# A change to a kernel

A Trainium2 kernel in raw Bass. Each change is traced through the code before it is run; then its result is given, and at the end why.

## The inputs

From the reference program:

~~~python
D_MODEL = 1024
BATCH = 1
SEQ = 512
DEPTH = 1
D_MIX = D_MODEL
CONV_CH = D_MIX // 2
CONV_GROUPS = 8
CONV_K = 3
ATT_HEADS = 8
ATT_W = D_MIX - CONV_CH
HEAD_DIM = ATT_W // ATT_HEADS
Q_BLOCK = 128
PROJ_COLS = 3 * CONV_CH + 3 * ATT_W + ATT_HEADS
PEER_HEADS = 8
N_KEYS = 128
N_EXPERTS = N_KEYS * N_KEYS
PEER_TOPK = 16
D_KEY = 256
TOKEN_CHUNK = 128
EPS = 1e-6
kernel_name = "hymba_conv_fox_peer_adaln_block"
_drawn_inputs = setup_inputs
def setup_inputs(seed: int = 0) -> dict:
    key = jax.random.key(seed)
    ks = jax.random.split(key, 17)
    nrm = jax.random.normal
    f32 = jnp.float32
    return {
        "x": nrm(ks[0], (BATCH, SEQ, D_MODEL), f32),
        "c": nrm(ks[1], (BATCH, D_MODEL), f32),
        "w_ada": nrm(ks[2], (DEPTH, D_MODEL, 6 * D_MODEL), f32) * (0.5 * D_MODEL ** -0.5),
        "b_ada": 0.01 * nrm(ks[3], (DEPTH, 6 * D_MODEL), f32),
        "norm1_g": 1.0 + 0.02 * nrm(ks[4], (DEPTH, D_MODEL), f32),
        "w_in": nrm(ks[5], (DEPTH, D_MODEL, PROJ_COLS), f32) * D_MODEL ** -0.5,
        "b_fgate": jax.random.uniform(ks[6], (DEPTH, ATT_HEADS), f32, 1.0, 4.0),
        "conv_w": nrm(ks[7], (DEPTH, CONV_K, CONV_CH), f32) * CONV_K ** -0.5,
        "q_norm_g": 1.0 + 0.02 * nrm(ks[8], (DEPTH, HEAD_DIM), f32),
        "k_norm_g": 1.0 + 0.02 * nrm(ks[9], (DEPTH, HEAD_DIM), f32),
        "w_out": nrm(ks[10], (DEPTH, D_MIX, D_MODEL), f32) * D_MIX ** -0.5,
        "norm2_g": 1.0 + 0.02 * nrm(ks[11], (DEPTH, D_MODEL), f32),
        "w_peer_q": nrm(ks[12], (DEPTH, D_MODEL, PEER_HEADS * D_KEY), f32) * D_MODEL ** -0.5,
        "sub_keys_1": nrm(ks[13], (DEPTH, N_KEYS, D_KEY // 2), f32) * (D_KEY // 2) ** -0.5,
        "sub_keys_2": nrm(ks[14], (DEPTH, N_KEYS, D_KEY // 2), f32) * (D_KEY // 2) ** -0.5,
        "expert_u": nrm(ks[15], (DEPTH, N_EXPERTS, D_MODEL), f32) * D_MODEL ** -0.5,
        "expert_v": nrm(ks[16], (DEPTH, N_EXPERTS, D_MODEL), f32) * 0.5,
    }
def setup_inputs(seed=0):
    import zlib
    import numpy as np
    out = dict(_drawn_inputs(seed))
    spreads = {}
    factors = {'b_ada': 3.659,
     'norm1_g': 4.715,
     'q_norm_g': 64.0,
     'k_norm_g': 64.0,
     'norm2_g': 39.632,
     'b_fgate': 16.799}
    for name, (base, spread) in spreads.items():
        noise = np.random.default_rng([zlib.crc32(name.encode()), seed]).standard_normal(out[name].shape)
        drawn = base * np.exp(spread * noise) if base else spread * noise
        out[name] = __import__('jax').numpy.asarray(drawn.astype(out[name].dtype))
    for name, factor in factors.items():
        out[name] = (out[name] * factor).astype(out[name].dtype)
    return out
~~~

## The kernel

This version passes the check below. Parts that the changes do not touch are left out, as marked.

~~~python
from contextlib import ExitStack
import concourse.bass as bass
from concourse import mybir
F32 = mybir.dt.float32
F32R = mybir.dt.float32r
BF16 = mybir.dt.bfloat16
U32 = mybir.dt.uint32
ALU = mybir.AluOpType
ACT = mybir.ActivationFunctionType
AX = mybir.AxisListType
P = 128
D = 1024
T = 512
DK = D // P
TT = T // P
HEADS = 8
HD = 64
CT = 4
# ... lines 19 to 22 left out
LOWEST = -3.0e38
MASKED = -1.0e30
RING = 4
LINE = 1024
AREA = 107 * 1024 + 256
C_V, C_Q, C_CONV, C_OUT, C_PEER, C_U, C_E = 0, 4, 12, 24, 32, 48, 176
ADA = 48
LATE_PARTS = (2, 4, 5, 3)
HEAD_TILES = (0, 3, 3, 2, 3, 3, 2, 3)
OUT_TILES = (2, 2, 2, 2, 2, 2, 1, 0)
# ... lines 33 to 35 left out
QW = D // QUARTERS
# ... lines 37 to 42 left out
HALF = T // 2
PAIR = TT // 2
ROWS = 8
SPLIT = D // 2
COEFS = 4
# ... lines 48 to 61 left out
DECAY_RING = 3
SM_C, SM_BADA, SM_G1, SM_G2, SM_CW, SM_GQ, SM_GK, SM_BF = 0, 8, 56, 64, 72, 84, 85, 86
SM_N = SM_BF + 1
def build(nc, x_t, small, w_fg, sub_keys, w_ada, w_front, out_t):
# ... lines 66 to 68 left out
    with ExitStack() as ctx:
        def sb(name, shape, dt):
            return ctx.enter_context(nc.sbuf_tensor(name, shape, dt))
        def sem(name):
            return ctx.enter_context(nc.semaphore(name))
        mod = sb("mod", [P, ADA], F32)
        stat = sb("stat", [P, 2, 4, TT], F32)
# ... lines 76 to 81 left out
        identb = sb("identb", [P, P], BF16)
        maskb = sb("maskb", [P, P], BF16)
# ... lines 84 to 87 left out
        ahi = sb("ahi", [P, DK, T], F32R)
        alo = sb("alo", [P, DK, T], F32R)
# ... lines 90 to 94 left out
        gqs = sb("gqs", [P, 1], F32)
# ... lines 96 to 98 left out
        def at(name, kib, shape, dt):
            n = 4 if dt != BF16 else 2
            for d in shape[1:]:
                n *= d
            assert area + kib * 1024 + n <= area + AREA, (name, area, kib, n)
            return nc.alloc_sbuf_tensor_at(name, shape, dt, offset=int(area + kib * 1024))
        ada1 = at("ada1", 0, [P, 2 * DK, D], F32)
        adasum1 = at("adasum1", 66, [P, QUARTERS, 2 * QW], F32)
        wfg = at("wfg", 60, [P, D], F32)
        wfg_hi = at("wfg_hi", 0, [P, D], F32R)
        wfg_lo = at("wfg_lo", 4, [P, D], F32R)
        fz = at("fz", 56, [HEADS, 6, T], F32)
        qsq_hi = at("qsq_hi", 8, [P, 2, T], F32R)
        qsq_lo = at("qsq_lo", 12, [P, 2, T], F32R)
# ... lines 113 to 119 stand in the diff
                 for b in range(2)]
        probs_t = [[at(f"probs_t{b}_{k}", (66 + (0, 2, 3.5, 4.5)[k], (14, 77, 30, 78.5)[k])[b], [P, T - k * P], F32)
                    for k in range(TT)] for b in range(2)]
        decay = at("decay", 71, [P, DECAY_RING, T], F32)
        zbuf = at("zbuf", 79, [P, T + 2], F32)
        neg_f = at("neg_f", 68, [HEADS, T], F32)
# ... lines 126 to 133 left out
        diag = at("diag", 62, [P, TT, P], F32)
# ... lines 135 to 144 left out
        top_v = at("top_v", 30, [P, TT, 2 * PH, TOPK], F32)
        top_i = at("top_i", 34, [P, TT, 2 * PH, TOPK], U32)
# ... lines 147 to 157 left out
        esum = at("esum", 101.5, [P, 2, TT * PH], F32)
# ... lines 159 to 181 left out
        root = sb("root", [P, 2, TT], F32)
        ps = ctx.enter_context(nc.psum_tensor("ps", [P, 8, 512], F32))
# ... lines 184 to 187 left out
        norm_sums = ps[:, 2, 0:TT]
# ... lines 189 to 203 left out
        sums = [ps[:, 4:6, :].rearrange("p b n -> p (b n)"), ps[:, 7, :]]
# ... lines 205 to 209 left out
        def dense_turned(pair):
            return ps[:, 2 * (pair % 2) + pair // 2, :]
        raw_loaded = [sem(f"raw_loaded{s}") for s in range(RING)]
        hi_ready = sem("hi_ready")
        lo_ready = sem("lo_ready")
        chunk_used = sem("chunk_used")
# ... lines 216 to 221 stand in the diff
        silu_ready = sem("silu_ready")
        ada1_in = [sem(f"ada1_in{k}") for k in range(2 * DK)]
        ada1_summed = sem("ada1_summed")
        ada1_done = sem("ada1_done")
        ada2_in = [sem(f"ada2_in{k}") for k in range(ADA_RING)]
        ada2_used = sem("ada2_used")
# ... lines 228 to 245 left out
        alo_first_ready = sem("alo_first_ready")
        alo_ready = sem("alo_ready")
        wfg_hi_ready = sem("wfg_hi_ready")
        wfg_lo_ready = sem("wfg_lo_ready")
        v_taken = sem("v_taken")
        fg_done = sem("fg_done")
# ... lines 252 to 258 stand in the diff
        head_ones_ready = sem("head_ones_ready")
        qss_ready = sem("qss_ready")
        qstd_ready = sem("qstd_ready")
        qk_ready = sem("qk_ready")
        decay_stored = sem("decay_stored")
        decay_in = [sem(f"decay_in{d}") for d in range(DECAY_RING)]
        logits_done = sem("logits_done")
        logits_taken = sem("logits_taken")
        max_ready = sem("max_ready")
        exp_ready = sem("exp_ready")
        probs_ready = sem("probs_ready")
        pt_done = sem("pt_done")
# ... lines 271 to 314 left out
        turned = sem("turned")
        out_done = sem("out_done")
        dense_done = sem("dense_done")
        dense_taken = [sem(f"dense_taken{t}") for t in range(PAIR)]
        out_ready = sem("out_ready")
        stored = sem("stored")
# ... lines 321 to 327 stand in the diff
        def chunks_to_take(h):
            return [before - 1] if h == 0 else step_chunks(h - 1)
        def head_tiles(h):
            return range(sum(HEAD_TILES[:h]), sum(HEAD_TILES[:h + 1]))
        def out_tiles(j):
            first = sum(HEAD_TILES) + sum(OUT_TILES[:j])
            return range(first, first + OUT_TILES[j])
        def lo_parts(n, k):
            return (alo_first_ready, alo_ready)[n], k + 1
        def conv_bank(n):
            return (6, 5)[n] if n < before else n % 2
        def conv_taken(n):
            return ((cgate_ready, z_ready, yconv_ready)[n % 3], n // 3 + 1)
# ... lines 341 to 350 left out
        def _(sp):
            def load(c, slot, lo_before):
                if lo_before is not None:
                    sp.wait_ge(lo_ready, lo_before)
                sp.dma_start(raw[:, slot, :], w_front[c]).then_inc(raw_loaded[slot], 16)
            def load_slab(g, j, slot, lo_before):
                sp.wait_ge(lo_ready, lo_before)
                some = w_front[bass.ds(g * RING + C_U, RING), :, 2 * j * P:2 * (j + 1) * P]
                sp.dma_start(raw[:, slot, :].rearrange("p (c n) -> p c n", c=RING), some.rearrange("c p n -> p c n"))\
                  .then_inc(raw_loaded[slot], 16)
            def load_again(e, s):
                if isinstance(e, int) and e < POOL_LO + RING:
                    sp.wait_ge(lo_ready, C_E + e - RING + 1)
                else:
                    sp.wait_ge(u_lo_ready, e - (POOL_LO + RING - 1))
                sp.dma_start(raw[:, s % RING, :], w_front[C_U + e]).then_inc(raw_loaded[s % RING], 16)
            def values_load(e, s):
                if not isinstance(e, int) or e >= RING:
                    if not whole(e - RING):
                        sp.wait_ge(values_ready, halves_left(e - RING))
                    sp.wait_ge(value_lo_ready, e - (RING - 1))
                sp.dma_start(values_in[:, s % RING, :], w_front[C_E + e]).then_inc(values_loaded[s % RING], 16)
            def load_front(c):
                load(c, c % RING, c - RING + 1 if c >= RING else None)
            sp.dma_start(sm[:, :], small).then_inc(small_in, 16)
            for half in range(2):
                some = slice(half * DK // 2, (half + 1) * DK // 2)
                sp.dma_start(xt[:, some, :], x_t[:, some, :]).then_inc(x_in[half], 16)
            def ada_rows(k, part):
                return w_ada[k * P:(k + 1) * P, part * D:(part + 1) * D]
            for q in range(QUARTERS):
                for j in range(DK // 2):
                    for part in range(2):
                        first = part * D + q * QW
                        some = w_ada[2 * j * P:(2 * j + 2) * P, first:first + QW].rearrange("(k p) c -> p k c", k=2)
                        sp.dma_start(ada_pair(q, j)[:, :, part, :], some).then_inc(ada1_in[q * DK // 2 + j], 16)
                load_front(q)
            for c in range(RING, 2 * RING - 1):
                load_front(c)
# ... lines 390 to 399 stand in the diff
                if c == C_Q + RING + 4:
                    sp.wait_ge(neg_f_ready, 1)
                    sp.dma_start(decay_dram, neg_f[:, :]).then_inc(decay_stored, 16)
            sp.wait_ge(decay_stored, 16)
            for h in range(DECAY_RING):
                decay_load(h)
            sp.wait_ge(qk_ready, 2 * CT)
            def ada_load(a):
                if a >= ADA_RING:
                    sp.wait_ge(ada2_used, a - ADA_RING + 1)
                sp.dma_start(ada2[:, a % ADA_RING, :], ada_rows(a % DK, LATE_PARTS[a // DK]))\
                  .then_inc(ada2_in[a % ADA_RING], 16)
            for h in range(HEADS):
                tiles = head_tiles(h)
                if 1 <= h <= HEADS - DECAY_RING:
                    decay_load(h + DECAY_RING - 1)
                for a in tiles[:ADA_RING]:
                    ada_load(a)
                for n in step_chunks(h):
                    load_front(C_CONV + n + RING)
# ... lines 420 to 429 left out
            def u_step(e, q, s, again=None):
# ... lines 431 to 434 left out
                if s == RING - 1:
                    for t in range(PAIR):
                        sp.wait_ge(gelu_done, e + 2 + t)
                        sp.dma_start(gelu_dram[t, :, q, :], gelus[t]).then_inc(gelu_stored[t], 16)
            def gate_store(b, buf):
                sp.wait_ge(scat_added, 8 * b + 10)
# ... lines 441 to 452 left out
            def gate_load(g, buf):
                sp.dma_start(gates[:, buf, :, :], gate_dram[g]).then_inc(gate_in[buf], 16)
            for e in range(U_C, NK):
                u_step(e, e // RING, e % RING, again=e - (NK - 7) if e >= NK - 7 else None)
                if e == U_C + 10:
                    for b in range(2):
                        sp.wait_ge(gate_stored[b], 16 * (BLOCKS // 2 + 1))
# ... lines 460 to 463 left out
            def v_step(e, s, chunk=True, values=True, group=None):
# ... lines 465 to 468 left out
                if group is not None:
                    sp.wait_ge(prod_ready, e + 1)
# ... lines 471 to 475 left out
            for n, j in enumerate(DENSE_ORDER):
                sp.wait_ge(out_ready, DK + n + 1)
                sp.dma_start(out_t[j * P:(j + 1) * P, :], xt[:, j, :]).then_inc(stored, 16)
            sp.wait_ge(stored, 16 * DK)
        @block.gpsimd
        def _(pool):
            g = nc.gpsimd
            g.memset(ones[:, :], 1.0).then_inc(consts, 1)
            g.memset(ident[:, :], 0.0).then_inc(consts, 1)
            g.memset(identb[:, :], 0.0).then_inc(consts, 1)
            g.memset(head_ones[:, :], 0.0).then_inc(consts, 1)
            g.memset(maskb[:, :], 0.0).then_inc(consts, 1)
            g.memset(zbuf[:, 0:2], 0.0).then_inc(consts, 1)
            g.iota(iota_key[:, :], [[1, NK]], base=0, channel_multiplier=0,
                   allow_small_or_imprecise_dtypes=True).then_inc(consts, 1)
            g.iota(iota_slot[:, :], [[1, TOPK]], base=0, channel_multiplier=0,
                   allow_small_or_imprecise_dtypes=True).then_inc(consts, 1)
            pool.wait_ge(consts, 8)
            g.affine_select(out=ident[:, :], in_=ident[:, :], compare_op=ALU.not_equal, fill=1.0, base=0,
                            pattern=[[-1, P]], channel_multiplier=1).then_inc(consts, 1)
            g.affine_select(out=identb[:, :], in_=identb[:, :], compare_op=ALU.not_equal, fill=1.0, base=0,
                            pattern=[[-1, P]], channel_multiplier=1).then_inc(consts, 1)
            g.affine_select(out=maskb[:, :], in_=maskb[:, :], compare_op=ALU.is_ge, fill=MASKED, base=0,
                            pattern=[[-1, P]], channel_multiplier=1).then_inc(consts, 1)
            for b in range(P // HD):
                part = slice(b * HD, (b + 1) * HD)
                pool.wait_ge(consts, 11 + b)
                g.memset(head_ones[part, part], 1.0).then_inc(consts, 1)
            def lo_part(c, s):
                pool.wait_ge(hi_ready, c + 1)
                g.tensor_tensor(wlo[:, s, :], raw[:, s, :], whi[:, s, :].bitcast(F32), ALU.subtract)\
                 .then_inc(lo_ready, 1)
            pool.wait_ge(consts, 13)
# ... lines 509 to 511 left out
            for i in range(PAIRS_ON_DVE, DK // 2):
                pool.wait_ge(sq_ready, 2 * i + 2)
                first, second = (squares[2 * i + n][:, :] for n in range(2))
                g.tensor_tensor(first, first, second, ALU.add).then_inc(sq_paired_pool, 1)
            for c in range(RING):
# ... lines 517 to 519 left out
                for k in range(2 * c + SCALED_FIRST, min(2 * c + SCALED_FIRST + 2, DK)):
                    g.tensor_tensor(scaled[k][:, :], xt[:, k, :], rstd[:, :], ALU.mult).then_inc(scaled_pool_ready, 1)
                for k in (2 * c, 2 * c + 1):
                    pool.wait_ge(hfull_ready, k + 1)
                    g.tensor_tensor(alo[:, k, :], hfull[:, k % 2, :], ahi[:, k, :].bitcast(F32), ALU.subtract)\
                     .then_inc(alo_first_ready, 1)
            for c in range(RING, 2 * RING):
                lo_part(c, c % RING)
# ... lines 528 to 539 stand in the diff
            def fetch_row(m):
                n, t, slot = m // PAIR, m % PAIR, m % ROWS
                if m >= ROWS:
                    pool.wait_ge(row_added, m - ROWS + 1)
                g.indirect_dma_start(rows[slot][:, :], None, w_front.rearrange("c p n -> (c p) n"),
                                     bass.IndirectOffsetOnAxis(row_at[:, t * P + n:t * P + n + 1], 0))\
# ... lines 546 to 568 left out
        def _(act):
            a = nc.scalar
            def split(c, slot, loads, used):
                act.wait_ge(raw_loaded[slot], 16 * loads)
                if used is not None:
                    act.wait_ge(chunk_used, used)
# ... lines 575 to 584 left out
            a.activation(silu[:, 0, :], sm[:, SM_C:SM_C + DK], ACT.Exp, scale=-1.0).then_inc(exp_c, 1)
            def square(out, k):
                a.activation(out, xt[:, k, :], ACT.Square).then_inc(sq_ready, 1)
            def norm_root(n, out, sums):
                act.wait_ge(ss_ready, n + 1)
                a.activation(out, sums, ACT.Sqrt, bias=eps[:, :], scale=1.0 / D).then_inc(std_ready, 1)
            def modulated_hi(k, part):
                act.wait_ge(hraw_ready, k + 1)
                a.activation(ahi[:, k, :], hraw2[:, k % 2, :], ACT.Identity, bias=sh(part, k)).then_inc(ahi_ready, 1)
            def first_hi(k):
# ... lines 595 to 599 left out
                scale, shift = gs[:, 0, k:k + 1], sh(0, k)
                a.activation(ahi[:, k, :], scaled[k][:, :], ACT.Identity, bias=shift, scale=scale).then_inc(ahi_ready, 1)
                if k >= 2:
                    act.wait_ge(alo_first_ready, k - 1)
                a.activation(hfull[:, k % 2, :], scaled[k][:, :], ACT.Identity, bias=shift, scale=scale).then_inc(hfull_ready, 1)
# ... lines 605 to 617 left out
            act.wait_ge(consts, 13)
# ... lines 619 to 621 left out
            act.wait_ge(chunk_used, C_Q)
# ... lines 623 to 625 left out
            a.activation(fz[:, 3, :], fz[:, 2, :], ACT.Exp).then_inc(fg_ln, 1)
            act.wait_ge(fg_ln, 1)
            a.activation(fz[:, 4, :], fz[:, 3, :], ACT.Ln, bias=1.0).then_inc(fg_ln, 1)
            def head_root(i):
# ... lines 630 to 632 left out
                a.activation(std[:, i % 2, :], ps[:, 3 + i % 2, :], ACT.Sqrt, bias=eps[:, :], scale=1.0 / HD)\
                 .then_inc(qstd_ready, 1)
            for i in range(2 * CT):
                split_front(C_Q + i + 3)
                act.wait_ge(chunk_used, C_Q + i + 1)
                if i >= 2:
                    act.wait_ge(qsq_lo_ready, i - 1)
                a.activation(sq[:, i % 2, :], ps[:, QK_BANKS[i % 4], :], ACT.Square).then_inc(qsq_ready, 1)
# ... lines 641 to 646 left out
            def conv_part(n):
                act.wait_ge(chunk_used, C_CONV + n + 1)
                i = n // 3
                if n % 3 == 0:
                    if i >= 1:
                        act.wait_ge(z_ready, i)
                    a.activation(cgate[:, :], ps[:, conv_bank(n), :], ACT.Copy).then_inc(cgate_ready, 1)
                elif n % 3 == 2:
                    act.wait_ge(yconv_ready, i + 1)
                    a.activation(yhi[:, i, :], yconv[:, :], ACT.Copy).then_inc(yconv_hi, 1)
            split_front(C_CONV + 3)
            head_root(2 * CT - 1)
            act.wait_ge(qk_ready, 2 * CT)
            conv_part(0)
            split_front(C_CONV + 4)
            for h in range(HEADS + 1):
                if h < HEADS:
# ... lines 664 to 683 stand in the diff
                if h >= 2 and h % 2 == 0:
                    act.wait_ge(pv_done, h // 2)
                    a.activation(yhi[:, CT + h // 2 - 1, :], ps[:, 6, :], ACT.Copy).then_inc(att_hi, 1)
            for j in range(DK):
                split_front(C_OUT + j + 3)
                act.wait_ge(x_updated, j + 1)
# ... lines 690 to 700 left out
            for c in range(2 * PH):
                split_front(C_PEER + c + 3)
                act.wait_ge(chunk_used, C_PEER + c + 1)
# ... lines 704 to 713 left out
            def group_gelu(e, q):
# ... lines 715 to 717 left out
                act.wait_ge(chunk_used, e + (C_U + 1))
# ... lines 719 to 723 left out
            def weights_exp(pair):
                act.wait_ge(topk_done, pair + 1)
                some = slice(pair * HALF, (pair + 1) * HALF)
                a.activation(picked[:, 2, some], picked[:, 2, some], ACT.Exp).then_inc(gate_exp, 1)
# ... lines 728 to 748 left out
            def again_split(e, q, s):
                act.wait_ge(raw_loaded[s], 16 * (q + (C_E // RING + 1)))
                if isinstance(e, int) and e < PAIRED:
                    act.wait_ge(chunk_used, C_E + e - RING + 1)
                else:
                    act.wait_ge(chunk_used, e + (C_E - PAIRED + 1))
# ... lines 755 to 766 left out
            def v_step(e, q, s, chunk=True, take=True):
                act.wait_ge(chunk_used, e + (C_E + 1))
# ... lines 769 to 796 left out
        def _(dve):
# ... lines 798 to 806 left out
            v.tensor_tensor(silu[:, 0, :], sm[:, SM_C:SM_C + DK], silu[:, 2, :], ALU.mult).then_inc(silu_ready, 1)
            def add_square(k):
# ... lines 809 to 811 left out
                else:
                    dve.drain()
                    v.tensor_tensor(sqsum[:, :] if k == DK - 2 else squares_so_far, squares_so_far, sq2[:, k % 2, :],
                                    ALU.add).then_inc(sq_added, 1)
            def token_reciprocals():
# ... lines 817 to 819 left out
                for t in range(TT):
                    v.tensor_scalar(diag[:, t, :], ident[:, :], root[:, 1, t:t + 1], None, ALU.mult).then_inc(diag_ready, 1)
            def make_hraw(k):
# ... lines 823 to 826 left out
                v.scalar_tensor_tensor(hraw2[:, k % 2, :], xt[:, k, :], gs[:, 1, k:k + 1],
                                       rstds[1],
                                       ALU.mult, ALU.mult).then_inc(hraw_ready, 1)
            def make_alo(k, part):
                dve.wait_ge(ahi_ready, DK + k + 1)
                v.scalar_tensor_tensor(alo[:, k, :], hraw2[:, k % 2, :], sh(part, k),
                                       ahi[:, k, :].bitcast(F32),
                                       ALU.add, ALU.subtract).then_inc(alo_ready, 1)
# ... lines 835 to 840 left out
            def ada_term(total, k, tile, ready, so_far):
                if k == 0:
                    v.tensor_scalar(total, tile, silu[:, 0, 0:1], None, ALU.mult).then_inc(ready, 1)
                else:
                    v.scalar_tensor_tensor(total, tile, silu[:, 0, k:k + 1], so_far, ALU.mult, ALU.add).then_inc(ready, 1)
            def take_mod(n, done, bank=7):
                first = LATE_PARTS[n] * DK
                dve.wait_ge(adasum_done, done)
                v.tensor_tensor(mod[:, first:first + DK], ps[:, bank, first:first + DK],
                                sm[:, SM_BADA + first:SM_BADA + first + DK], ALU.add).then_inc(mod_ready, 1)
            def pair_squares(i):
                dve.wait_ge(sq_ready, 2 * i + 2)
                first, second = (squares[2 * i + n][:, :] for n in range(2))
                v.tensor_tensor(first, first, second, ALU.add).then_inc(sq_paired, 1)
# ... lines 855 to 866 left out
            def first_mod(q):
# ... lines 868 to 870 left out
                v.tensor_tensor(columns(mod[:, 0:2 * DK]), columns(ps[:, 7, 0:2 * DK]),
                                columns(sm[:, SM_BADA:SM_BADA + 2 * DK]), ALU.add).then_inc(mod_ready, 1)
                dve.drain()
                k0 = 2 * q
                v.scalar_tensor_tensor(gs[:, 0, k0:k0 + 2], mod[:, DK + k0:DK + k0 + 2], 1.0,
                                       sm[:, SM_G1 + k0:SM_G1 + k0 + 2], ALU.add, ALU.mult).then_inc(gs_ready, 1)
# ... lines 877 to 883 left out
            for k in range(SCALED_FIRST):
                v.tensor_tensor(scaled[k][:, :], xt[:, k, :], rstds[0], ALU.mult).then_inc(scaled_ready, 1)
# ... lines 886 to 892 left out
            v.tensor_scalar(fz[:, 0, :], ps[0:HEADS, 5, :], sm[0:HEADS, SM_BF:SM_BF + 1], None, ALU.add)
            dve.drain()
            v.tensor_scalar(fz[:, 1, :], fz[:, 0, :], -1.0, None, ALU.mult)
# ... lines 896 to 902 left out
            v.tensor_tensor_scan(neg_f[:, :], fz[:, 1, :], fz[:, 0, :], 0.0, ALU.mult, ALU.add)\
# ... lines 904 to 910 left out
            def head_normed(i):
                dve.drain()
                dve.wait_ge(qstd_ready, i + 1)
                v.reciprocal(rstd[:, :], std[:, i % 2, :])
                dve.drain()
                if i >= CT:
                    v.scalar_tensor_tensor(kn[:, i % CT, :], ps[:, QK_BANKS[i % 4], :], sm[:, SM_GK:SM_GK + 1], rstd[:, :],
                                           ALU.mult, ALU.mult).then_inc(qk_ready, 1)
# ... lines 919 to 925 stand in the diff
                head_squares_lo(i)
                if i >= 1:
                    head_normed(i - 1)
            head_normed(2 * CT - 1)
            def conv_part(n):
                i = n // 3
                if n % 3 == 1:
                    dve.wait_ge(cgate_ready, i + 1)
                    dve.wait_ge(chunk_used, C_CONV + n + 1)
                    v.tensor_tensor(zbuf[:, 2:T + 2], ps[:, conv_bank(n), :], cgate[:, :], ALU.mult).then_inc(z_ready, 1)
                    dve.drain()
                    w = [sm[:, SM_CW + 3 * i + k:SM_CW + 3 * i + k + 1] for k in range(3)]
                    v.tensor_scalar(taps[:, :], zbuf[:, 0:T], w[0], None, ALU.mult)
                    for k in (1, 2):
                        dve.drain()
                        v.scalar_tensor_tensor(taps[:, :], zbuf[:, k:T + k], w[k], taps[:, :], ALU.mult, ALU.add)
                    dve.drain()
                elif n % 3 == 2:
                    dve.wait_ge(chunk_used, C_CONV + n + 1)
                    v.tensor_tensor(yconv[:, :], ps[:, conv_bank(n), :], taps[:, :], ALU.mult).then_inc(yconv_ready, 1)
# ... lines 946 to 958 left out
                    ada_term(adasum3[:, :] if a == ADA_LATE - 1 else total, a % DK, ada2[:, a % ADA_RING, :], ada2_used, total)
            def heads_lo(pair):
                k = CT + pair
                dve.wait_ge(att_hi, pair + 1)
                v.tensor_tensor(ylo[:, k, :], ps[:, 6, :], yhi[:, k, :].bitcast(F32), ALU.subtract)\
# ... lines 964 to 981 stand in the diff
                    conv_part(n)
                if h < HEADS:
                    dve.wait_ge(exp_ready, 4 * h + 4)
                    v.reciprocal(stat[:, b, 3, :], stat[:, b, 2, :])
                    dve.drain()
                    for q in range(TT):
                        last = v.tensor_scalar(probs[b][q][:, :], probs[b][q][:, :], stat[:, b, 3, q:q + 1], None,
                                               ALU.mult)
                    last.then_inc(probs_ready, 1)
                for n in chunks_to_take(h):
                    conv_lo(n)
                if h < HEADS:
                    ada_late(head_tiles(h))
            heads_lo(CT - 1)
# ... lines 996 to 998 left out
            v.scalar_tensor_tensor(gs[:, 1, :], mod[:, 4 * DK:5 * DK], 1.0, sm[:, SM_G2:SM_G2 + DK],
                                   ALU.add, ALU.mult)
            for j in range(DK):
                if j >= 1:
                    add_square(j - 1)
                dve.wait_ge(chunk_used, C_OUT + j + 1)
                v.scalar_tensor_tensor(xt[:, j, :], ps[:, j % 2, :], sh(2, j), xt[:, j, :], ALU.mult, ALU.add)\
# ... lines 1006 to 1011 left out
            def rank_scores(c):
                dve.wait_ge(scores_taken, c + 1)
                tiles = [scores[:, c % SCORE_RING, t * NK:(t + 1) * NK] for t in range(TT)]
                rest = [scores_b[:, t * NK:(t + 1) * NK] for t in range(TT)]
                for t in range(TT):
                    v.max(top_v[:, t, c, 0:8], tiles[t])
                dve.drain()
                for t in range(TT):
                    v.match_replace(rest[t], top_v[:, t, c, 0:8], tiles[t], LOWEST)
# ... lines 1021 to 1075 left out
            def weights_normed(pair):
                dve.wait_ge(gate_exp, pair + 1)
# ... lines 1078 to 1102 left out
            def make_onehots(g, s):
# ... lines 1104 to 1106 left out
                first, second, hi, lo = (tok[:, m, tokens].unsqueeze(2).to_broadcast(wide) for m in range(4))
# ... lines 1108 to 1113 left out
                v.tensor_tensor(o[:, :, 2 * NK:3 * NK], same, lo, ALU.mult).then_inc(onehot_ready, 1)
# ... lines 1115 to 1143 left out
            for t in range(PAIR):
                some = slice(t * P, (t + 1) * P)
# ... lines 1146 to 1149 left out
            def make_prod(e):
# ... lines 1151 to 1156 left out
                v.tensor_tensor(prod[:, e % PAIRED, :].rearrange("p (b t) -> p b t", t=TOK_BLOCK),
                                gelu_of(e).rearrange("p (b t) -> p b t", t=TOK_BLOCK),
                                gates[:, g % 2, :, s * TOK_BLOCK:(s + 1) * TOK_BLOCK], ALU.mult).then_inc(prod_ready, 1)
# ... lines 1160 to 1163 left out
            def scale_coefs(b):
                dve.wait_ge(coef_in[b % COEF_RING], 16 * PAIR * COEFS * (b // COEF_RING + 1))
                some = slice(b * COEFS, (b + 1) * COEFS)
# ... lines 1167 to 1211 left out
            def add_out(j, f):
# ... lines 1213 to 1215 left out
                v.scalar_tensor_tensor(x_j, total, sh(5, j), x_j, ALU.mult, ALU.add).then_inc(out_ready, 1)
# ... lines 1217 to 1228 left out
        def _(pe):
            mm = nc.tensor.matmul
            pe.sem_inc(scat_done, 4)
            def column(k):
                return slice(k * P, (k + 1) * P)
# ... lines 1234 to 1239 left out
            def weights(slot, k):
                return whi[:, slot, column(k)], wlo[:, slot, column(k)]
            def project(c, out, hi, lo):
                pe.wait_ge(lo_ready, c + 1)
                product(out, [(weights(c % RING, k), (hi[:, k, :], lo[:, k, :])) for k in range(DK)])\
                    .then_inc(chunk_used, 1)
            def project_as_ready(chunks, outs, hi, lo, waits):
                for n, (k, hi_wait, lo_wait) in enumerate(waits):
                    def lo_product(c, out):
                        last = mm(out, weights(c % RING, k)[0], lo[:, k, :], start=False, stop=n == DK - 1)
                        if n == DK - 1:
                            last.then_inc(chunk_used, 1)
                    pe.wait_ge(*(lo_wait if n else hi_wait))
                    for c, out in zip(chunks, outs):
                        if n == 0:
                            pe.wait_ge(lo_ready, c + 1)
                        wh, wl = weights(c % RING, k)
# ... lines 1257 to 1290 left out
            pe.wait_ge(consts, 13)
# ... lines 1292 to 1300 left out
            def value_products(k, acts, weight, final=False):
                c, half = C_V + k // 2, k % 2
                for t in range(TT):
                    last = mm(ps[:, t, :], acts[:, k, column(t)], weight[:, c % RING, half * T:(half + 1) * T],
                              start=k == 0 and acts is ahi and weight is whi, stop=final)
                return last
            for c in range(C_V, C_Q):
                first, second = 2 * (c - C_V), 2 * (c - C_V) + 1
                pe.wait_ge(hi_ready, c + 1)
                pe.wait_ge(ahi_ready, first + 1)
                value_products(first, ahi, whi)
                pe.wait_ge(lo_ready, c + 1)
                value_products(first, ahi, wlo)
                pe.wait_ge(ahi_ready, second + 1)
                value_products(second, ahi, whi)
                if c < C_Q - 1:
                    first_modulation(c - C_V + 1)
                value_products(second, ahi, wlo)
                pe.wait_ge(*lo_parts(0, first))
                value_products(first, alo, whi)
                pe.wait_ge(*lo_parts(0, second))
                value_products(second, alo, whi, final=second == DK - 1).then_inc(chunk_used, 1)
            pe.wait_ge(wfg_lo_ready, 1)
            product(ps[:, 5, :], [((wfg_hi[:, column(k)], wfg_lo[:, column(k)]), (ahi[:, k, :], alo[:, k, :]))
                                  for k in range(DK)]).then_inc(fg_done, 1)
            def head_squares(i):
                pe.wait_ge(qsq_lo_ready, i + 1)
                out = ps[:, 3 + i % 2, :]
                mm(out, head_ones_r[:, :], qsq_hi[:, i % 2, :], start=True, stop=False)
                mm(out, head_ones_r[:, :], qsq_lo[:, i % 2, :], start=False, stop=True).then_inc(qss_ready, 1)
            for i in range(2 * CT):
                if i < 3:
                    pe.wait_ge(v_taken, i + 1)
                elif i >= 4:
                    pe.wait_ge(qk_ready, i - 3)
                project(C_Q + i, ps[:, QK_BANKS[i % 4], :], ahi, alo)
                if i == 1:
                    pe.wait_ge(v_taken, TT)
# ... lines 1339 to 1351 stand in the diff
                    pe.wait_ge(pt_taken, 4 * h + k - 1)
                for q in range(k, TT):
                    last = nc.tensor.transpose(ps[:, 4 + k % 2, column(q)], probs[h % 2][q][:, column(k)], ident[:, :])
                last.then_inc(pt_done, 1)
            def weighted_values(pair):
                if pair >= 1:
                    pe.wait_ge(att_lo, pair)
                pe.wait_ge(pt_taken, 8 * pair + 8)
                for k in range(TT):
                    for b in range(2):
                        h = 2 * pair + b
# ... lines 1363 to 1394 stand in the diff
                    for n in step_chunks(h)[1:]:
                        conv_chunk(n)
            project_as_ready([C_OUT], [ps[:, 0, :]], yhi, ylo,
                             [(CT + k, (att_hi, k + 1), (att_lo, k + 1)) for k in range(CT - 1)]
                             + [(k, (yconv_hi, k + 1), (yconv_lo, k + 1)) for k in range(CT)]
                             + [(DK - 1, (att_hi, CT), (att_lo, CT))])
            for j in range(1, DK):
                if j >= 2:
                    pe.wait_ge(x_updated, j - 1)
                project(C_OUT + j, ps[:, j % 2, :], yhi, ylo)
            def token_sums(tile, first=False, final=False):
                for t in range(TT):
                    last = mm(norm_sums[:, t:t + 1], tile[:, column(t)], ones[:, 0:1], start=first and t == 0, stop=final,
# ... lines 1408 to 1412 left out
            token_sums(sqsum, first=True)
            pe.wait_ge(sq_ready, 2 * DK)
            token_sums(sq2[:, (DK - 1) % 2, :], final=True).then_inc(ss_ready, 1)
            for t in range(TT):
                pe.wait_ge(diag_ready, t + 1)
                last = mm(rstds[1][:, column(t)], ones[:, :], diag[:, t, :], start=True, stop=True)
            last.then_inc(rstd_ready, 1)
            late_modulation(2, bank=6)
            def key_scores(c):
# ... lines 1422 to 1424 left out
                for t in range(TT):
                    last = mm(ps[:, 2 + c % 2, column(t)], pq[:, c % 2, column(t)], keys[:, c % 2, :],
# ... lines 1427 to 1429 left out
            project_as_ready([C_PEER, C_PEER + 1], [ps[:, 0, :], ps[:, 1, :]], ahi, alo,
# ... lines 1431 to 1438 left out
            def u_slab(e, s):
                pe.wait_ge(lo_ready, e + (C_U + 1))
                wh, wl = (w[:, s % RING, :].rearrange("p (c k n) -> p c k n", c=RING, k=2) for w in (whi, wlo))
# ... lines 1442 to 1453 left out
                last.then_inc(chunk_used, 1)
# ... lines 1455 to 1484 left out
            def split_products(e, half, final):
                slot = e % PAIRED
                some = slice(half * SPLIT, (half + 1) * SPLIT)
# ... lines 1488 to 1511 left out
            def again(e, s):
# ... lines 1513 to 1518 left out
                else:
                    pe.wait_ge(lo_ready, e + (C_E + 1))
                product(u_again, [(weights(s % PAIRED, k), (ahi[:, k, 0:HALF], alo[:, k, 0:HALF])) for k in range(DK)])\
                    .then_inc(chunk_used, 1)
# ... lines 1523 to 1531 left out
            def turn(pair):
# ... lines 1533 to 1592 left out
~~~

## The check

Each version is built for the chip and then run in the instruction-level simulator with its race detector on. The run must end, and the outputs must be finite and agree with the reference within bounds. A version can fail by a data race, a semaphore race, a deadlock, NaN or inf, wrong values, a read of memory that it has not written, or a refusal by the build. The simulator fills memory that was never written with NaN and refuses most reads of bytes that still belong to an earlier tile.

## Change 1, to the kernel above

~~~diff
--- before.py
+++ after.py
@@ -113,7 +113,9 @@
         head_ones_r = at("head_ones_r", 16, [P, P], F32R)
         yhi = at("yhi", 0, [P, DK, T], F32R)
         ylo = at("ylo", 16, [P, DK, T], F32R)
-        q_of = [at(f"q_of{h}", (32, 34, 36, 38, 81.25, 101.25, 103.25, 105.25)[h], [P, T], F32) for h in range(HEADS)]
+        q_pairs = [at(f"q_pair{i}", 32 + 2 * i, [P, T], F32) for i in range(CT)]
+        identb_x = at("identb_x", 81.25, [P, P], BF16)
+        maskb_x = at("maskb_x", 81.5, [P, P], BF16)
         kn = at("kn", 40, [P, CT, T], F32)
         vt = at("vt", 48, [P, TT, T], F32)
         probs = [[at(f"probs{b}_{q}", 56 + 5 * b + q * (q + 1) / 4, [P, (q + 1) * P], F32) for q in range(TT)]
@@ -216,6 +218,7 @@
         small_in = sem("small_in")
         x_in = [sem(f"x_in{half}") for half in range(2)]
         wfg_in = sem("wfg_in")
+        halves_in = sem("halves_in")
         keys_in = sem("keys_in")
         consts = sem("consts")
         exp_c = sem("exp_c")
@@ -252,7 +255,6 @@
         fg_neg = sem("fg_neg")
         fg_ln = sem("fg_ln")
         neg_f_ready = sem("neg_f_ready")
-        zeros_ready = sem("zeros_ready")
         qsq_ready = sem("qsq_ready")
         qsq_hi_ready = sem("qsq_hi_ready")
         qsq_lo_ready = sem("qsq_lo_ready")
@@ -321,7 +323,7 @@
         QK_BANKS = (0, 1, 2, 7)
         def sh(part, k):
             return mod[:, part * DK + k:part * DK + k + 1]
-        before, twice = 2, (2, 5)
+        before, twice = 2, (2, 4)
         def step_chunks(h):
             first = before + h + sum(h > k for k in twice)
             return [first] + ([first + 1] if h in twice else [])
@@ -390,10 +392,14 @@
             sp.wait_ge(ada1_done, QUARTERS)
             sp.dma_start(wfg[:, :], w_fg).then_inc(wfg_in, 16)
             sp.dma_start(keys[:, :, :], sub_keys).then_inc(keys_in, 16)
+            sp.wait_ge(consts, 13)
+            for tile, other in ((identb, identb_x), (maskb, maskb_x)):
+                for b in range(2):
+                    sp.dma_start(other[b * HD:(b + 1) * HD, :], tile[(1 - b) * HD:(2 - b) * HD, :]).then_inc(halves_in, 16)
             def decay_load(h):
                 d = h % DECAY_RING
                 if h >= DECAY_RING:
-                    sp.wait_ge(logits_taken, 4 * (h - DECAY_RING + 1))
+                    sp.wait_ge(logits_taken, 8 * ((h - DECAY_RING) // 2 + 1))
                 sp.dma_start(decay[:, d, :], decay_dram[h:h + 1, :].to_broadcast([P, T])).then_inc(decay_in[d], 16)
             for c in range(2 * RING - 1, C_CONV + before + RING):
                 load_front(c)
@@ -528,12 +534,6 @@
             pool.wait_ge(ada1_done, QUARTERS)
             pool.wait_ge(hfull_ready, DK)
             pool.wait_ge(lo_ready, 2 * RING)
-            for h in range(HEADS):
-                other = slice((1 - h % 2) * HD, (2 - h % 2) * HD)
-                if h >= 1:
-                    pool.wait_ge(zeros_ready, h)
-                g.memset(q_of[h][other, :], 0.0).then_inc(zeros_ready, 1)
-            pool.wait_ge(zeros_ready, HEADS)
             with pool.Fori(2, C_E // RING) as i:
                 for s in range(RING):
                     lo_part(i * RING + s, s)
@@ -664,20 +664,25 @@
                     split_front(C_CONV + step_chunks(h)[0] + 3)
                 if h == 1:
                     act.wait_ge(decay_stored, 16)
+                if h % 2 == 1:
+                    for n in chunks_to_take(h):
+                        conv_part(n)
                 if h >= 1:
                     for k in range(TT):
                         act.wait_ge(pt_done, 4 * (h - 1) + k + 1)
                         if h >= 3:
                             act.wait_ge(pv_done, (h - 1) // 2)
                         a.activation(probs_t[(h - 1) % 2][k][:, :], ps[:, 4 + k % 2, k * P:T], ACT.Copy).then_inc(pt_taken, 1)
-                if h < HEADS:
-                    act.wait_ge(max_ready, h + 1)
-                    for q in range(TT):
-                        pr = probs[h % 2][q]
-                        a.activation(pr[:, :], pr[:, :], ACT.Exp, bias=stat[:, h % 2, 1, q:q + 1],
-                                     accum_out=stat[:, h % 2, 2, q:q + 1]).then_inc(exp_ready, 1)
-                for n in chunks_to_take(h):
-                    conv_part(n)
+                if h < HEADS and h % 2 == 0:
+                    act.wait_ge(max_ready, h // 2 + 1)
+                    for b in range(2):
+                        for q in range(TT):
+                            pr = probs[b][q]
+                            a.activation(pr[:, :], pr[:, :], ACT.Exp, bias=stat[:, b, 1, q:q + 1],
+                                         accum_out=stat[:, b, 2, q:q + 1]).then_inc(exp_ready, 1)
+                if h % 2 == 0:
+                    for n in chunks_to_take(h):
+                        conv_part(n)
                 if h < HEADS:
                     for n in step_chunks(h)[1:]:
                         split_front(C_CONV + n + 3)
@@ -919,7 +924,7 @@
                     return
                 for b in range(2):
                     own = slice(b * HD, (b + 1) * HD)
-                    last = v.scalar_tensor_tensor(q_of[2 * i + b][own, :], ps[own, QK_BANKS[i % 4], :], gqs[own, :],
+                    last = v.scalar_tensor_tensor(q_pairs[i][own, :], ps[own, QK_BANKS[i % 4], :], gqs[own, :],
                                                   rstd[own, :], ALU.mult, ALU.mult)
                 last.then_inc(qk_ready, 1)
             for i in range(2 * CT):
@@ -964,18 +969,23 @@
                  .then_inc(att_lo, 1)
             for h in range(HEADS + 1):
                 b = h % 2
-                if h < HEADS:
-                    dve.wait_ge(decay_in[h % DECAY_RING], 16 * (h // DECAY_RING + 1))
+                if h < HEADS and b == 0:
+                    for own in (h, h + 1):
+                        dve.wait_ge(decay_in[own % DECAY_RING], 16 * (own // DECAY_RING + 1))
                     if h >= 2:
                         dve.wait_ge(pt_done, 4 * (h - 1))
                     for q in range(TT):
                         n = (q + 1) * P
-                        dve.wait_ge(logits_done, 4 * h + q + 1)
-                        v.tensor_tensor_reduce(out=probs[b][q][:, :], in0=ps[:, 2 + q % 2, 0:n], in1=decay[:, h % DECAY_RING, 0:n],
-                                               scale=1.0, scalar=LOWEST, op0=ALU.add, op1=ALU.max,
-                                               accum_out=stat[:, b, 0, q:q + 1]).then_inc(logits_taken, 1)
+                        if h >= 2:
+                            dve.wait_ge(pt_done, 4 * (h - 1) + q + 1)
+                        for m in range(2):
+                            dve.wait_ge(logits_done, 4 * h + 2 * q + m + 1)
+                            v.tensor_tensor_reduce(out=probs[m][q][:, :], in0=ps[:, 2 + m, 0:n],
+                                                   in1=decay[:, (h + m) % DECAY_RING, 0:n],
+                                                   scale=1.0, scalar=LOWEST, op0=ALU.add, op1=ALU.max,
+                                                   accum_out=stat[:, m, 0, q:q + 1]).then_inc(logits_taken, 1)
                     dve.drain()
-                    v.tensor_scalar(stat[:, b, 1, :], stat[:, b, 0, :], -1.0, None, ALU.mult).then_inc(max_ready, 1)
+                    v.tensor_scalar(stat[:, :, 1, :], stat[:, :, 0, :], -1.0, None, ALU.mult).then_inc(max_ready, 1)
                 if h >= 3 and h % 2 == 1:
                     heads_lo(h // 2 - 1)
                 for n in chunks_to_take(h):
@@ -1339,13 +1349,19 @@
                     pe.wait_ge(head_ones_ready, 1)
                 if i >= 1:
                     head_squares(i - 1)
-            def logits(h, q):
+            def logits(pair, q):
                 n = (q + 1) * P
-                if 4 * h + q >= 2:
-                    pe.wait_ge(logits_taken, 4 * h + q - 1)
-                mm(ps[:, 2 + q % 2, 0:n], q_of[h][:, column(q)], kn[:, h // 2, 0:n], start=True, stop=False)
-                mm(ps[:, 2 + q % 2, column(q)], identb[:, :], maskb[:, :], start=False, stop=True)\
-                    .then_inc(logits_done, 1)
+                if 8 * pair + 2 * q >= 2:
+                    pe.wait_ge(logits_taken, 8 * pair + 2 * q)
+                own = [slice(b * HD, (b + 1) * HD) for b in range(2)]
+                for b in range(2):
+                    mm(ps[:, 2 + b, 0:n], q_pairs[pair][own[b], column(q)], kn[own[b], pair, 0:n],
+                       start=True, stop=False)
+                for turn, (one, mask) in enumerate(((identb, maskb), (identb_x, maskb_x))):
+                    for b in range(2):
+                        last = mm(ps[:, 2 + b, column(q)], one[own[b], :], mask[own[b], :], start=False, stop=turn == 1)
+                        if turn == 1:
+                            last.then_inc(logits_done, 1)
             def probs_transposed(h, k):
                 pe.wait_ge(probs_ready, h + 1)
                 if 4 * h + k >= 2:
@@ -1363,32 +1379,55 @@
                         last = mm(ps[b * HD:(b + 1) * HD, 6, k * P:T], vt[:, k, h * HD:(h + 1) * HD], probs_t[b][k][:, :],
                                   start=k == 0, stop=k == TT - 1)
                 last.then_inc(pv_done, 1)
+            def conv_piece(n, i):
+                c, out = C_CONV + n, ps[:, conv_bank(n), :]
+                if i == 0:
+                    if n >= before + 2:
+                        pe.wait_ge(*conv_taken(n - 2))
+                    pe.wait_ge(lo_ready, c + 1)
+                for k in (2 * i, 2 * i + 1):
+                    wh, wl = weights(c % RING, k)
+                    mm(out, wh, ahi[:, k, :], start=k == 0, stop=False)
+                    mm(out, wh, alo[:, k, :], start=False, stop=False)
+                    last = mm(out, wl, ahi[:, k, :], start=False, stop=k == DK - 1)
+                if i == TT - 1:
+                    last.then_inc(chunk_used, 1)
             def conv_chunk(n):
-                if n >= before + 2:
-                    pe.wait_ge(*conv_taken(n - 2))
-                project(C_CONV + n, ps[:, conv_bank(n), :], ahi, alo)
+                for i in range(TT):
+                    conv_piece(n, i)
             pe.wait_ge(neg_f_ready, 1)
             conv_chunk(0)
             head_squares(2 * CT - 1)
             pe.wait_ge(qk_ready, 2 * CT - 1)
             conv_chunk(1)
-            pe.wait_ge(zeros_ready, HEADS)
             pe.wait_ge(qk_ready, 2 * CT)
             for h in range(HEADS + 1):
-                for pair in range(2):
-                    if h < HEADS:
-                        logits(h, 2 * pair)
-                        logits(h, 2 * pair + 1)
-                    if h == 1 and pair == 0:
-                        for n in range(before):
-                            pe.wait_ge(*conv_taken(n))
-                    if h >= 1:
-                        probs_transposed(h - 1, 2 * pair)
-                        probs_transposed(h - 1, 2 * pair + 1)
+                if h == 1:
+                    for n in range(before):
+                        pe.wait_ge(*conv_taken(n))
+                if h == 0:
+                    pe.wait_ge(halves_in, 64)
+                first = step_chunks(h)[0]
+                if h % 2 == 1:
+                    for i in range(TT - 1):
+                        conv_piece(first, i)
+                    probs_transposed(h - 1, 0)
+                    probs_transposed(h - 1, 1)
+                    conv_piece(first, TT - 1)
+                    probs_transposed(h - 1, 2)
+                    probs_transposed(h - 1, 3)
+                else:
+                    if h >= 2:
+                        probs_transposed(h - 1, 0)
+                        probs_transposed(h - 1, 1)
+                    for q in range(TT):
+                        if h < HEADS:
+                            logits(h // 2, q)
+                            conv_piece(first, q)
+                        if h >= 2 and q < 2:
+                            probs_transposed(h - 1, 2 + q)
                 if h in (4, 7):
                     late_modulation((h - 4) // 3)
-                if h < HEADS:
-                    conv_chunk(step_chunks(h)[0])
                 if h >= 2 and h % 2 == 0:
                     weighted_values(h // 2 - 1)
                 if h < HEADS:
~~~

### Trace

1. Hunks in order.
 - `q_of` (eight zero-padded tiles) becomes `q_pairs` (four tiles, 32–40 KiB), plus bf16 `identb_x` (81.25) and `maskb_x` (81.5).
 - `halves_in` is added and `zeros_ready` dropped.
 - `twice` goes from (2,5) to (2,4).
 - SP gains four half-swap DMAs, and `decay_load` waits per pair.
 - Pool loses its `q_of` memsets.
 - ACT does exps for two heads at even h, and conv parts earlier at odd h.
 - DVE takes logits of both heads at even h into `probs[0]`, `probs[1]`, from banks 2 and 3.
 - PE logits use 64-row tiles and conv chunks are cut into four pieces.

2. Arithmetic of the logits. `q_pairs[i][own,:]` is written for both halves by DVE before `qk_ready`, so all 128 partitions hold data. Head 2i+b contracts `kn[own[b], pair, 0:n]`, 64 rows: the same sum as before, without zeros. Does the mask survive the split? Turn 0 for b=0 gives mask rows 0–63. Turn 1 uses `identb_x[0:64]`=identb[64:128] and `maskb_x[0:64]`=maskb[64:128], giving rows 64–127. For b=1 the halves come in the other order. The full mask lands in each bank.

3. Row tiles and banks. The Trainium skill's PSUM page says different row tiles must not write one bank at once. Here b=0 writes only bank 2 and b=1 only bank 3 in all six matmuls. Each bank gets `start=True` once, then accumulates, so no bit clearing crosses groups. Conv pieces use banks 0/1 and transposes 4/5, so interleaving breaks no accumulation.

4. Logits counts. PE adds 2 to `logits_done` per q, b=0 first. DVE waits `4 * h + 2 * q + m + 1`; with h=2, q=1, m=1 that is 12, and PE has reached 8+2·1+2=12. PE before (pair 1, q=1) waits `logits_taken` 10: both reads of the previous q are done. The last trip, pair 3 q=3, waits 30 of 32.

5. `probs` reuse. At h=2 DVE writes `probs[0][q]` after `pt_done` 4, all transposes of head 0. `probs[1][q]` is written after `pt_done` 5+q. Tile q is read by transposes k=0..q, so that count is exact. PE at h=2 issues T(1,0), T(1,1), logits 0, piece 0, T(1,2), logits 1, piece 1, T(1,3), logits 2. DVE's q=2 needs 7, which is T(1,2), issued earlier; T(1,2) needs `pt_taken` 5, an ACT copy ahead of ACT's exps. No cycle here.

6. Stats and exp. `max_ready` is awaited as `h // 2 + 1`: 1, 2, 3, 4 for h=0, 2, 4, 6, matching one increment per even h. `stat[:, :, 1, :]` covers both heads, after a drain. Eight exps per pair make `exp_ready` 4h+4 hold for head h in order. DVE's normalisation of head 1 precedes `max_ready` 2, so ACT's next write of `stat[:,1,2,:]` is ordered. `probs[1]` (61–66 KiB) is now first written at h=0, over `fz`; DVE has finished the scan, which needed ACT's logs.

7. Chunk schedule. `step_chunks` gives 2; 3; 4,5; 6; 7,8; 9; 10; 11: all of 2..11. At h=8 `first`=12, but no piece is issued, since that branch is guarded by `h < HEADS`. Splits run C_CONV+5, 6, 7, 8 and on to C_OUT+2, so `split_front(C_OUT + j + 3)` continues unbroken.

8. Conv deadlock? PE h=1 waits `conv_taken(1)`=`z_ready` 1, done by DVE at h=0 before its exp wait. Chunk 5 (h=2) waits `cgate_ready` 2, from ACT's `conv_part(3)` after the h=2 exps, whose logits PE issued earlier. Chunk 6 (h=3) waits `z_ready` 2: DVE h=3 runs `heads_lo(0)`, needing `att_hi` 1, which ACT finishes at the end of h=2. ACT's odd-h `conv_part(5)` waits `yconv_ready` 2 from the same DVE trip, before any transpose of that trip is needed.
 - Chunk 8 waits `cgate_ready` 3 from ACT h=4; chunk 9 waits `z_ready` 3 from DVE h=5; chunk 11 waits `cgate_ready` 4 from ACT h=6. The last, `conv_part(11)`, is met at h=8. Each producer precedes its consumer.

9. Decay. `decay_load(5)` reuses head 2's slot and waits `8 * (1 // 2... )`; evaluated properly, (5−3)//2+1=2, so 16: pair 1 complete. `decay_load(7)` waits 24. DVE at h=4 needs heads 4 and 5, issued at SP trips 2 and 3; at h=6 it needs heads 6 and 7, from trips 4 and 5. Pair 1 needs head 3, issued at trip 1 after 8. No circular wait appears.

10. Late modulation. At h=4 it needs eight tiles; heads 0–3 supply 0+3+3+2=8 on DVE by h=3. At h=7, heads 4–6 supply 3+3+2=8. Neither DVE trip waits on the PE trip concerned.

11. The swap DMAs. SP waits `consts` 13, so `identb` and `maskb` are final. Four DMAs add 64, and PE waits for exactly 64 before the first logits; a DMA may cross partitions. Bytes: 81.25–81.75 KiB, above `zbuf`, which ends near 81.01.

12. Who owned 81.25 before? Pool's memset of the old `q_of[4]` stood after `ada1_done` and `hfull_ready` DK; the new DMA has only `ada1_done` QUARTERS. Could a `scaled` tile or other early temporary lie there still unread? `first_hi(6)` and `first_hi(7)` read `scaled[6]` and `scaled[7]` after that point. Printed neighbours are clear: `ada1` ends at 64 and `adasum1` near 74. The placements of `scaled`, `hfull` and the other early tiles are left out, so an overlap is possible but not shown. Later writers of these bytes before h=6 are likewise unprinted.

13. Legality. Operands start at partitions 0 or 64, in matching rows, with SBUF sources and PSUM outputs. The loop name `turn` is local to `logits`. No printed line still uses `zeros_ready` or `q_of`.

14. Weighing: counts, banks and reuse close on printed lines. The riskiest new access is the early write of `identb_x` and `maskb_x`, whose reading is closed by `pe.wait_ge(halves_in, 64)`; its writing over earlier contents is ordered on printed lines only by `ada1_done`. A data race there is the main alternative. The forecast is a pass.

Verdict before the run: it passes the check (chance of passing: 66 in 100).

### Result

The version passed the check. It also gave the right result on a Trainium2 chip.

## Why change 1 passed

A near version failed with a data race:

~~~text
PsumBankConflict: PSUM bank conflict (core 0): PE WRITE(ps) and the earlier PE WRITE(ps) both use PSUM bank 2, partitions 0-31, and nothing orders them: the earlier instruction is PE instruction #428 and engine PE is only synchronized with PE instructions through #401. PSUM collision: two Tensor Engine matmuls from different row tiles (stationary operands at SBUF partitions 0 and 64, tiling mode 64x128) write the same PSUM bank quadrant (partitions 0-127 and 0-127) without ordering. The PE array runs different row tiles of one tiling mode concurrently; on trn2 this is NRT error 1004 (PSUM_COLLISION) at 4 or more fp32 columns per matmul and silently wrong sums at 1-2 columns.
[cut]
~~~

From that version to this one (the hunks that bear on the fault; 2 others are left out):

~~~diff
--- before.py
+++ after.py
@@ -114,5 +114,7 @@
         yhi = at("yhi", 0, [P, DK, T], F32R)
         ylo = at("ylo", 16, [P, DK, T], F32R)
-        q_of = [at(f"q_of{h}", (32, 34, 36, 38, 81.25, 101.25, 103.25, 105.25)[h], [P, T], F32) for h in range(HEADS)]
+        q_pairs = [at(f"q_pair{i}", 32 + 2 * i, [P, T], F32) for i in range(CT)]
+        identb_x = at("identb_x", 81.25, [P, P], BF16)
+        maskb_x = at("maskb_x", 81.5, [P, P], BF16)
         kn = at("kn", 40, [P, CT, T], F32)
         vt = at("vt", 48, [P, TT, T], F32)
@@ -390,4 +393,8 @@
             sp.dma_start(wfg[:, :], w_fg).then_inc(wfg_in, 16)
             sp.dma_start(keys[:, :, :], sub_keys).then_inc(keys_in, 16)
+            sp.wait_ge(consts, 13)
+            for tile, other in ((identb, identb_x), (maskb, maskb_x)):
+                for b in range(2):
+                    sp.dma_start(other[b * HD:(b + 1) * HD, :], tile[(1 - b) * HD:(2 - b) * HD, :]).then_inc(halves_in, 16)
             def decay_load(h):
                 d = h % DECAY_RING
@@ -1349,10 +1356,9 @@
                 own = [slice(b * HD, (b + 1) * HD) for b in range(2)]
                 for b in range(2):
-                    mm(ps[:, 2 + b, 0:n], q_of[2 * pair + b][own[b], column(q)], kn[own[b], pair, 0:n],
+                    mm(ps[:, 2 + b, 0:n], q_pairs[pair][own[b], column(q)], kn[own[b], pair, 0:n],
                        start=True, stop=False)
-                for turn in range(2):
+                for turn, (one, mask) in enumerate(((identb, maskb), (identb_x, maskb_x))):
                     for b in range(2):
-                        some = own[(b + turn) % 2]
-                        last = mm(ps[:, 2 + b, column(q)], identb[some, :], maskb[some, :], start=False, stop=turn == 1)
+                        last = mm(ps[:, 2 + b, column(q)], one[own[b], :], mask[own[b], :], start=False, stop=turn == 1)
                         if turn == 1:
                             last.then_inc(logits_done, 1)
@@ -1400,4 +1406,6 @@
                     for n in range(before):
                         pe.wait_ge(*conv_taken(n))
+                if h == 0:
+                    pe.wait_ge(halves_in, 64)
                 first = step_chunks(h)[0]
                 if h % 2 == 1:
~~~

The place most likely to break is `logits`, where 64-row matmuls share a bank. The Trainium skill's PSUM page says that different row tiles may not access one bank at the same time, and that software must keep them apart.

Here bank `2 + b` is written only from rows `own[b]`. The QK product uses `q_pairs[pair][own[b], column(q)]`, and both mask turns use `one[own[b], :]`. The swapped copies `identb_x` and `maskb_x` supply the other 64 mask rows from the same partitions. Four DMAs fill them, and `pe.wait_ge(halves_in, 64)` holds PE until all four have landed.

The near version took `some = own[(b + turn) % 2]`. For b=0, turn 1 read `identb[some, :]` at partition 64 and wrote bank 2, after turn 0 and the QK product had written that bank from partition 0, with no wait between them. The message gives bank 2, stationary operands at partitions 0 and 64, and PE synchronized only through #401 against #428. The write at partition 64 is likely this turn 1 mask matmul; the message does not name the source line. It also says that PE runs different row tiles concurrently. A chip run of the near version: not run; by the message, its 128-column matmuls would raise error 1004.

The trace in hindsight. The forecast was right. Step 3 decided it: rows `own[0]` write only bank 2 and rows `own[1]` only bank 3 in all six matmuls, which is the rule that the near version broke. Step 2 shows that the swapped halves still add the whole mask.

Step 12 is false in "the new DMA has only `ada1_done` QUARTERS". SP also waits `consts` 13 just before these DMAs, and its earlier `load_front` calls for chunks 4, 5 and 6 wait `lo_ready` 1, 2 and 3. Step 14 repeats it with "only by `ada1_done`".

Step 12's doubt over early temporaries at 81.25 KiB rested on left-out lines. The pass settles it for the simulator's race detector; the chip run shows only a right result.

To carry over. When full-height matmuls are split into row tiles, list for each PSUM bank the start partition of every matmul that writes it, mask additions included. Two different row tiles of one tiling mode in one PSUM bank quadrant need a wait or an explicit drain between them, or operands moved to the same partitions.
